# A change to a kernel

A Trainium2 kernel in raw Bass for eight cores. Each change is traced through the code before it is run; then its result is given, and at the end why.

## The inputs

From the reference program:

~~~python
D_MODEL = 1024
BATCH = 8
SEQ = 2048
DEPTH = 2
DEC_BATCH = 128
DEC_SEQ = 8
PAST_LEN = 16384
PAGE_SIZE = 128
N_MIXERS = 2
POOL_WINDOWS = (2, 4, 8, 16)
N_POOL_GROUPS = len(POOL_WINDOWS)
POOL_GROUP = D_MODEL // N_POOL_GROUPS
POOL_BUF = max(POOL_WINDOWS) - 1
CHUNK = 128
D_SGU = D_MODEL
N_SGU_GROUPS = 4
SGU_GROUP = D_SGU // N_SGU_GROUPS
D_FF = 4 * D_MODEL
EPS = 1e-6
N_POOL_LAYERS = (DEPTH + 1) // 2
N_SGU_LAYERS = DEPTH // 2
kernel_name = "pool_sgu_hybrid_decode_step"
def setup_inputs(seed: int = 0) -> dict:
    key = jax.random.key(seed)
    ks = jax.random.split(key, 24)
    f32 = jnp.float32
    nrm = lambda k, s, scale: jax.random.normal(k, s, f32) * scale
    return {
        "x_prompt": nrm(ks[0], (BATCH, SEQ, D_MODEL), 1.0),
        "x_sample": nrm(ks[1], (DEC_BATCH, DEC_SEQ, D_MODEL), 1.0),
        "c_prompt": nrm(ks[2], (BATCH, D_MODEL), 1.0),
        "c_sample": nrm(ks[3], (DEC_BATCH, D_MODEL), 1.0),
        "state_pool": nrm(ks[4], (N_POOL_LAYERS, DEC_BATCH, POOL_BUF, D_MODEL), 1.0),
        "norm_g": 1.0 + nrm(ks[5], (DEPTH, 2, D_MODEL), 0.05),
        "w_ada": nrm(ks[6], (DEPTH, D_MODEL, 6 * D_MODEL), 0.5 * D_MODEL ** -0.5),
        "b_ada": nrm(ks[7], (DEPTH, 6 * D_MODEL), 0.01),
        "w_pool": nrm(ks[8], (N_POOL_LAYERS, N_POOL_GROUPS, POOL_GROUP, POOL_GROUP), POOL_GROUP ** -0.5),
        "pool_scale": 1.0 + nrm(ks[9], (N_POOL_LAYERS, D_MODEL), 0.05),
        "sgu_w_in": nrm(ks[10], (N_SGU_LAYERS, D_MODEL, 2 * D_SGU), D_MODEL ** -0.5),
        "sgu_b_in": nrm(ks[11], (N_SGU_LAYERS, 2 * D_SGU), 0.01),
        "sgu_ln_g": 1.0 + nrm(ks[12], (N_SGU_LAYERS, D_SGU), 0.05),
        "sgu_ln_b": nrm(ks[13], (N_SGU_LAYERS, D_SGU), 0.01),
        "sgu_w_sp": nrm(ks[14], (N_SGU_LAYERS, N_SGU_GROUPS, CHUNK, CHUNK), CHUNK ** -0.5),
        "sgu_b_sp": 1.0 + nrm(ks[15], (N_SGU_LAYERS, N_SGU_GROUPS, CHUNK), 0.05),
        "sgu_w_out": nrm(ks[16], (N_SGU_LAYERS, D_SGU, D_MODEL), D_SGU ** -0.5),
        "mlp_w1": nrm(ks[17], (DEPTH, D_MODEL, D_FF), D_MODEL ** -0.5),
        "mlp_w2": nrm(ks[18], (DEPTH, D_FF, D_MODEL), D_FF ** -0.5),
        "final_g": 1.0 + nrm(ks[19], (D_MODEL,), 0.05),
    }
~~~

## The kernel

This version passes the check below. Parts that the changes do not touch are left out, as marked.

~~~python
import numpy as np
import concourse.bass as bass
import concourse.mybir as mybir
from concourse.bass_utils import run_bass_kernel_spmd
F32 = mybir.dt.float32
BF16 = mybir.dt.bfloat16
ALU = mybir.AluOpType
AF = mybir.ActivationFunctionType
D = 1024
NDC = 8
TP = 2048
TS = 128
T = TP + TS
NSEQ = 17
DFF = 4096
EPS = 1e-6
# ... lines 17 to 23 stand in the diff
        (("ada", 0, 8), 5), (("ada", 0, 9), 0), (("ada", 0, 6), 1), (("ada", 0, 7), 2), (("w1", 0, 0), 4),
        (("ada", 0, 10), 5), (("ada", 0, 11), 0), (("w2", 0, 0), 1), (("w1", 0, 1), 2), (("ada", 0, 0), 5),
        (("ada", 0, 1), 0), (("w2", 0, 1), 3), (("ada", 1, 0), 5), (("ada", 1, 1), 0)]
for _b in range(2, 8):
    _s, _t = ((4, 5), (2, 3))[_b % 2]
# ... lines 29 to 37 stand in the diff
    out = np.zeros((len(PIECES), 128, 4096), np.float32)
    src = {"ada": lambda l, a: w_ada[l][:, a * 512:(a + 1) * 512], "w1": lambda l, a: w1[l][:, a * 512:(a + 1) * 512],
           "w2": lambda l, a: w2[l][a * 512:(a + 1) * 512, :], "inu": lambda l, a: w_in[:, a * 512:(a + 1) * 512],
           "inv": lambda l, a: w_in[:, D + a * 512:D + (a + 1) * 512], "out": lambda l, a: w_out[:, a * 512:(a + 1) * 512],
           "wpool": lambda l, a: w_pool.reshape(1024, 256)}
# ... lines 43 to 55 left out
    def up(self, *key):
        self.n += self.step
        self.book[(self.name,) + key] = self.n
        return self.h
    def at(self, *key):
        if self.book["counted"]:
            return self.book[(self.name,) + key]
        return self.book.get((self.name,) + key, 1)
def last_reader(key):
# ... lines 65 to 70 stand in the diff
    if w == "inv":
        return ("gv", 4, 2, a)
    return ({"inu": "gu", "out": "ot"}[w], 4, a * 4 + 3)
def weave(na, nb):
    j = 0
    for i in range(na):
        yield 0, i
        while j < nb and (j + 1) * na <= (i + 1) * nb:
# ... lines 79 to 85 stand in the diff
ASLOT[0, 0, GS] = ASLOT[0, 0, 4]
for _i, (_b, _g) in enumerate(steps(1)):
    ASLOT[1, _b, _g] = (_i + 2) % 4
def build(book):
    nc = bass.Bass("TRN2", target_bir_lowering=False)
    def din(name, shape):
        return nc.dram_tensor(name, list(shape), F32, kind="ExternalInput")
    def dout(name, shape):
        return nc.dram_tensor(name, list(shape), F32, kind="ExternalOutput")
# ... lines 95 to 109 left out
    o_npsb = dout("npsb_pack", [128, NDC * 128])
    o_vP = dout("vP", [128, D])
    o_vS = dout("vS", [128, D])
    def sb(name, shape, dt):
# ... lines 114 to 123 stand in the diff
    first = sb("first", [128, 128], BF16).ap()
    siluT = sb("siluT", [128, NDC, NSEQ], BF16).ap()
    R1s = sb("R1s", [128, 128], F32).ap()
    zl = sb("zl", [128, NDC, 16], F32).ap()
    Aw = sb("Aw", [128, 16], F32).ap()
# ... lines 129 to 133 left out
    ps = [nc.alloc_psum_tensor("ps%d" % i, [128, 512], F32).ap() for i in range(8)]
# ... lines 135 to 138 left out
    def arB(lo, n):
        return arb[:, lo // 2:lo // 2 + n]
    def bcast(ap, *dims):
        return bass.AP(ap.tensor, ap.offset, [list(ap.ap[0])] + [list(d) for d in dims])
    V0, BIAS, WSPO, BINV, STMP = 16384, 24576, 28672, 30720, 32768
    bias = arF(BIAS, 1024).rearrange("p (c t) -> p c t", t=128)
    wsp = arB(WSPO, 1024).rearrange("p (g k t) -> p g k t", g=4, k=2)
    binv = arB(BINV, 1024)
    PSZ = 528 * 4 * 2
# ... lines 148 to 153 stand in the diff
        base = modT[:, l, v, dc0, 1:2]
        if ndc == 1:
            return bcast(base, [1, 16], [0, 8])
        return bcast(base, [NSEQ, ndc], [1, 16], [0, 8])
    def mcol(l, v, dc):
        return modT[:, l, v, dc, 0:1]
    def hb(g):
        return GR[g][0] + 16 * (g + 1)
    def pv(key, b):
        return ring[SLOT[key]].rearrange("p (a b) -> p a b", b=b)
    def pool_w(kind, k):
        return ring[3].rearrange("p (q a b) -> p q a b", q=2, b=256)[:, kind, k, :]
    def poolsum(g):
        o2 = V0 + (g % 2) * 2 * PSZ
        o4 = o2 + PSZ
        return arB(o2, 4 * 528).rearrange("p (c t) -> p c t", t=528), arB(o4, 4 * 528).rearrange("p (c t) -> p c t", t=528)
    def ubuf(g):
        n = GR[g][1]
# ... lines 172 to 178 stand in the diff
        return hb(g), GR[g][1], 0
    def cols(tag):
        if tag == "ms":
            return TP, 128
# ... lines 183 to 196 left out
    def sig(name):
        return Signal(nc, name, book)
# ... lines 199 to 202 left out
    ring_in = [dma("ring_in%d" % i) for i in range(NRING)]
# ... lines 204 to 207 left out
    v_out = {"P": dma("vP_out"), "S": dma("vS_out")}
    acc = sig("acc")
# ... lines 210 to 217 left out
    hid_d = sig("hidden_done")
# ... lines 219 to 224 left out
    z_d = sig("z_done")
# ... lines 226 to 229 left out
    x_d = sig("x_done")
    st_d = sig("sample_scaled")
    zl_d = sig("zl_done")
    hist_d = sig("hist_done")
    smod_d = sig("sample_mod")
    tab_d = sig("table_done")
    lnst_d = sig("lnst_done")
    vn_d = sig("v_normed")
    mixb_d = sig("mix_biased")
# ... lines 239 to 250 stand in the diff
                pe.wait_ge(was.h, was.at(*k))
# ... lines 252 to 259 stand in the diff
            s = ring_in[SLOT[key]]
            pe.wait_ge(s.h, s.at(key))
        def stat(tag):
            t0, n = cols(tag)
            last = z_d if tag in INBANK else ln_d
            if tag in ("f1", "f0"):
                book[("bank", "st", tag)] = 6
                p = bank(6, y_d, tag, 3 if tag == "f0" else 7)
            elif tag in ("f3", "fr"):
                p = next_bank(("st", tag), y_d, tag, 7)
            elif tag[0] == "f":
                p = bank(NORMBANK, y_d, tag, max(d for d in range(8) if d not in SHARED.get(tag, ())))
            elif tag in INBANK:
                p = bank(NORMBANK, smod_d, "root") if tag == "g4" else bank(NORMBANK, z_d, tag, 3)
            else:
                p = bank(NORMBANK, last, tag)
            if tag in SUMMED:
                pe.wait_ge(add_d.h, add_d.at(tag, 7))
                pe.matmul(p[:, 0:n], ones, sqt[:, 4096:4096 + n], start=True, stop=True).then_inc(acc.up("st", tag), 1)
                return
            if tag == "p0":
                pe.wait_ge(const_d.h, const_d.at("ones"))
            for dc in range(NDC):
                pe.wait_ge(sq_d.h, sq_d.at(tag, dc))
                si = book.get(("sq", tag, dc), 0)
                ins = pe.matmul(p[:, 0:n], ones, sqt[:, si * 512:si * 512 + n], start=(dc == 0), stop=(dc == 7))
            ins.then_inc(acc.up("st", tag), 1)
        def ada(l, a):
# ... lines 288 to 291 left out
                pe.wait_ge(silu_d.h, silu_d.at("c"))
            for jj in range(4):
                for dc in range(NDC):
                    ins = pe.matmul(p[:, jj * 32:jj * 32 + NSEQ], pv(key, 512)[:, dc, jj * 128:(jj + 1) * 128], siluT[:, dc, :],
# ... lines 296 to 303 stand in the diff
            held[b] = None
            for _ in range(k):
                pe.matmul(ps[b], ones, bcast(ones, [0, 4], [1, 128]), start=True, stop=True)
        def pm(g, dco):
            t0, n = GR[g][0], (GR[g][1] if g < 4 else 256)
            c0 = hb(g)
            P2, P4 = poolsum(g)
# ... lines 311 to 328 left out
            if dco == 0:
# ... lines 330 to 332 left out
                else:
                    pe.wait_ge(z_d.h, z_d.at("halo", g - 1))
            if oc == 0:
                pe.wait_ge(z_d.h, z_d.at("p%d" % g, gi))
# ... lines 337 to 340 left out
            for i, (kind, k, ap, nn) in enumerate(lst):
                if g == 0 and oc == 0:
                    pe.wait_ge(poolw_d.h, poolw_d.at(k, kind))
                ins = pe.matmul(p[:, 0:nn], pool_w(kind, k)[:, oc * 128:(oc + 1) * 128], ap, start=(i == 0), stop=(i == len(lst) - 1))
            ins.then_inc(acc.up("pm", g, dco), 1)
        def up(l, b, g, fc):
            key = ("w1", l, b)
            c0, n, a0 = up_cols(l, b, g)
            p = next_bank(("up", l, b, g, fc), relu_d, l, b, g, fc)
            if fc == 0:
                need_piece(key)
                if b == 0 and g == GS:
                    pe.wait_ge(smod_d.h, smod_d.at(0, 1, 2))
                elif b == 0 and l == 1 and g == 4:
                    pe.wait_ge(smod_d.h, smod_d.at(1, 1, 2))
            for dc in range(NDC):
                if b == 0 and fc == 0 and g < GS:
                    if l == 0 and dc % 2:
                        pe.wait_ge(affv_d.h, affv_d.at("m%d" % g, dc))
                    else:
                        pe.wait_ge(affa_d.h, affa_d.at("mn"[l] + "%d" % g, dc))
                ins = pe.matmul(p[:, 0:n], pv(key, 512)[:, dc, fc * 128:(fc + 1) * 128], hT[:, dc, c0:c0 + n],
                                start=(dc == 0), stop=(dc == 7))
            ins.then_inc(acc.up("up", l, b, g, fc), 1)
        def dn(l, b, g, dco, part=None):
            key = ("w2", l, b)
            _, w, a0 = up_cols(l, b, g)
            if part is not None:
                a0, w = ((0, 256), (256, 128))[part]
            name = ("dn", l, b, g, dco) if part is None else ("dn", l, b, g, dco, part)
            if g == GS or (g == 4 and w == 384):
                p = next_bank(name, st_d, *name)
            else:
                p = next_bank(name, x_d, *name)
            if dco == 0:
                need_piece(key)
            av = hidden(l, b, g)
            for fc in range(4):
                if dco == 0:
                    pe.wait_ge(hid_d.h, hid_d.at(l, b, g, fc))
# ... lines 381 to 386 stand in the diff
            dS = arB(DS, 1024).rearrange("p (c t) -> p c t", t=128)
            if hf == 0:
                s = poolw_in
                pe.wait_ge(s.h, s.at("w"))
                pe.wait_ge(hist_d.h, hist_d.at("d", 3))
            for dq in range(4):
                gi, oc = (hf * 4 + dq) // 2, dq % 2
                for cc in range(2):
                    ins = pe.matmul(p[:, dq * 128:(dq + 1) * 128], Ww[:, gi * 2 + cc, oc * 128:(oc + 1) * 128], dS[:, gi * 2 + cc, :],
                                    start=(cc == 0), stop=(cc == 1))
            ins.then_inc(acc.up("sp", hf), 1)
        def tab():
            p = next_bank(("tab",), tab_d, "bias", 7)
            for gi in range(4):
                pe.wait_ge(tab_d.h, tab_d.at("wsp", gi))
                ins = pe.matmul(p[:, gi * 128:(gi + 1) * 128], ones, wsp[:, gi, 0, :], start=True, stop=True)
            ins.then_inc(acc.up("tab"), 1)
        def gu(g, fc):
            key = ("inu", 1, fc // 4)
            t0, n = GR[g]
# ... lines 407 to 409 left out
            for dc in range(NDC):
                if fc == 0:
                    pe.wait_ge(affv_d.h, affv_d.at("g%d" % g, dc))
                    if g == 4 and dc == 0:
                        pe.wait_ge(smod_d.h, smod_d.at(1, 0, 2))
                ins = pe.matmul(p[:, 0:n], pv(key, 512)[:, dc, (fc % 4) * 128:(fc % 4 + 1) * 128], hT[:, dc, hb(g):hb(g) + n],
                                start=(dc == 0), stop=(dc == 7))
            ins.then_inc(acc.up("gu", g, fc), 1)
# ... lines 418 to 429 left out
        def mx(g, cc):
            t0, n = GR[g]
            p = next_bank(("mx", g, cc), uv_d, g, cc)
            for tt in range(n // 128):
# ... lines 434 to 437 left out
                ins = pe.matmul(p[:, tt * 128:(tt + 1) * 128], hT[:, cc, c0:c0 + 128], wsp[:, cc // 2, kk, :], start=True, stop=True)
            ins.then_inc(acc.up("mx", g, cc), 1)
        def ot(g, dco):
# ... lines 441 to 446 left out
            for cc in range(NDC):
                if dco == 0:
                    pe.wait_ge(uv_d.h, uv_d.at(g, cc))
                ins = pe.matmul(p[:, 0:n], pv(key, 512)[:, cc, (dco % 4) * 128:(dco % 4 + 1) * 128], ubuf(g)[:, cc, :],
# ... lines 451 to 490 left out
        for fc in range(4):
# ... lines 492 to 541 left out
        for fc in range(4):
# ... lines 543 to 553 left out
        for b, g in steps(0)[7:]:
            pb, pg = (b, g - 1) if g else (b - 1, 4)
# ... lines 556 to 566 left out
        for kind, i in weave(8, 8):
# ... lines 568 to 594 left out
        for kind, i in weave(8, 4):
# ... lines 596 to 600 left out
        for kind, i in weave(4, 8):
# ... lines 602 to 605 left out
        for g in (2, 3):
            for kind, i in weave(4, 8):
# ... lines 608 to 611 left out
                else:
                    dn(1, 0, g - 2, i)
        for kind, i in weave(4, 16):
            if kind == 0:
                up(1, 0, 4, i)
# ... lines 617 to 648 stand in the diff
    def vslot(who):
        return V0 + 4096 * (VTURN.index(who) % 2)
    def scalar(act):
        slots = [None] * NSQ
        turn = [0]
        def claim(lo, hi, freed, *key):
            done = []
            for i in range(lo, hi):
                if slots[i] is not None and slots[i] not in done:
                    was, k = slots[i]
                    act.wait_ge(was.h, was.at(*k))
                    done.append(slots[i])
                slots[i] = (freed, key)
        def sq(tag, *dcs):
            t0, n = cols(tag)
            kind, g = tag[0], tag[1]
            for dc in dcs:
                if kind == "p":
                    if dc == 0:
                        s = x_in[int(g)]
                        act.wait_ge(s.h, s.at("x"))
                elif tag == "ms":
                    act.wait_ge(x_d.h, x_d.at("sp", dc // 4))
                elif kind == "m":
                    act.wait_ge(x_d.h, x_d.at("pm", int(g), dc))
                elif kind == "n":
# ... lines 675 to 684 stand in the diff
                    claim(2 * si, 2 * si + 2, add_d, tag, dc or 7)
                    if dc == 7:
                        slots[8] = (acc, ("st", tag))
                    o = sqf[:, 512 * si:512 * si + n]
                else:
                    si = turn[0]
                    turn[0] = (si + 1) % NSQ
                    book[("sq", tag, dc)] = si
                    claim(si, si + 1, acc, "st", tag)
                    o = sqt[:, si * 512:si * 512 + n]
                act.activation(out=o, in_=xT[:, dc, t0:t0 + n], func=AF.Square).then_inc(sq_d.up(tag, dc), 1)
        rheld = [None, None]
        def root(tag):
            t0, n = cols(tag)
            p = ps[book.get(("bank", "st", tag), NORMBANK)][:, 0:n]
            act.wait_ge(acc.h, acc.at("st", tag))
            if tag == "p0":
                act.wait_ge(const_d.h, const_d.at("epsd"))
            o = p
            if tag in RBUF:
                ri = RBUF[tag]
                if rheld[ri] is not None:
                    was, k = rheld[ri]
                    act.wait_ge(was.h, was.at(*k))
                rheld[ri] = {"ms": (smod_d, (0, 1, 0)), "n4": (smod_d, (1, 1, 0))}.get(tag, (z_d, (tag, 3)))
                if tag not in SHARED:
                    o = rstd[ri][:, 0:n]
            act.activation(out=o, in_=p, func=AF.Ln, bias=epsd[:, 0:1], scale=1.0).then_inc(ln_d.up(tag), 1)
            act.wait_ge(ln_d.h, ln_d.at(tag))
            if tag in SHARED:
                act.activation(out=rstd[RBUF[tag]][:, 0:n], in_=p, func=AF.Exp, scale=-0.5).then_inc(rootc_d.up(tag), 1)
            act.activation(out=o, in_=o, func=AF.Exp, scale=-0.5).then_inc(root_d.up(tag), 1)
        def aff(tag, *dcs):
# ... lines 718 to 720 left out
            for dc in dcs:
                hs = hT[:, dc, hb(g):hb(g) + n]
                act.wait_ge(z_d.h, z_d.at(tag, dc // 2))
                if g == 0 and dc % 4 == 0:
                    act.wait_ge(mod_d.h, mod_d.at(l, 8 + dc // 4, "gain"))
                    act.wait_ge(mod_d.h, mod_d.at(l, 6 + dc // 4, "sum"))
                act.activation(out=hs, in_=hs, func=AF.Identity, bias=mcol(l, 3, dc), scale=mcol(l, 4, dc)).then_inc(affa_d.up(tag, dc), 1)
        def relu(l, b, g, fc):
# ... lines 729 to 741 stand in the diff
            act.activation(out=av, in_=ps[book.get(("bank", "up", l, b, g, fc), 0)][:, 0:n], func=AF.Relu).then_inc(relu_d.up(l, b, g, fc), 1)
        def hid(l, b, g, fc):
            _, n, a0 = up_cols(l, b, g)
            av = hidden(l, b, g)[:, fc, a0:a0 + n]
            act.wait_ge(relu_d.h, relu_d.at(l, b, g, fc))
            act.activation(out=av, in_=av, func=AF.Square).then_inc(hid_d.up(l, b, g, fc), 1)
        def both(l, b, g, *fcs):
            for fc in fcs:
                relu(l, b, g, fc)
                hid(l, b, g, fc)
        def gelu_u(g, fc):
            n = GR[g][1]
            act.wait_ge(acc.h, acc.at("gu", g, fc))
            if fc == 0:
                act.wait_ge(acc.h, acc.at(*(("dn", 0, 7, 2 + 2 * g, 7) if g < 2 else ("ot", g - 2, 7))))
            act.activation(out=ubuf(g)[:, fc, :], in_=ps[book.get(("bank", "gu", g, fc), 0)][:, 0:n], func=AF.Gelu, bias=vcol(VBU + fc),
                           scale=1.0).then_inc(u_d.up(g, fc), 1)
        def gelu_v(g, tt):
            i = VTURN.index((g, tt))
            for hf in range(2):
                act.wait_ge(acc.h, acc.at("gv", g, tt, hf))
                if hf == 0:
                    if i < 2:
                        act.wait_ge(tab_d.h, tab_d.at("wsp", 3))
                    elif VTURN[i - 2] == "smod":
                        act.wait_ge(smod_d.h, smod_d.at(1, 0, 2))
# ... lines 768 to 771 left out
        def gain(tag, dc):
            t0, n = cols(tag)
            xs = xT[:, dc, t0:t0 + n]
# ... lines 775 to 868 left out
        for fc in range(8):
# ... lines 870 to 896 left out
        for fc in range(4):
# ... lines 898 to 900 left out
        both(1, 0, 2, 0, 1, 2)
        root("n4")
        both(1, 0, 2, 3)
        for fc in range(4):
# ... lines 905 to 937 stand in the diff
        sq("fr", *range(1, 8))
        root("fr")
    def vector(dve):
        pend = [None]
        def z(tag, *ds):
            t0, n = cols(tag)
# ... lines 944 to 947 left out
            for d in ds:
                if d == 0:
                    dve.wait_ge(root_d.h, root_d.at(tag))
                dve.tensor_tensor(out=hT[:, 2 * d:2 * d + 2, c0:c0 + n], in0=xT[:, 2 * d:2 * d + 2, t0:t0 + n],
                                  in1=bcast(R[:, 0:n], [0, 2], [1, n]), op=ALU.mult).then_inc(z_d.up(tag, d), 1)
        def halo(g):
            n = GR[g][1]
            a, b = hb(g) + n - 16, hb(g + 1) - 16
            dve.wait_ge(z_d.h, z_d.at("p%d" % g, 3))
            dve.tensor_copy(out=hT[:, :, b:b + 16], in_=hT[:, :, a:a + 16]).then_inc(z_d.up("halo", g), 1)
        def aff(tag, *dcs):
# ... lines 959 to 961 left out
            for dc in dcs:
                hs = hT[:, dc, hb(g):hb(g) + n]
                dve.wait_ge(z_d.h, z_d.at(tag, dc // 2))
# ... lines 965 to 969 left out
        def psum(g, w):
            n = GR[g][1] if g < 4 else 256
            h0, ext = hb(g) - 16, n + 16
            P2, P4 = poolsum(g)
# ... lines 974 to 1007 left out
        def xpm(g, *dcos):
            t0, n = GR[g][0], (GR[g][1] if g < 4 else 256)
            for dco in dcos:
                xs = xT[:, dco, t0:t0 + n]
# ... lines 1012 to 1019 left out
        def flush():
            if pend[0] is not None:
                done, name, dco, so = pend[0]
                pend[0] = None
                xs = xT[:, dco, TP:T]
                dve.wait_ge(st_d.h, st_d.at(*done))
                dve.tensor_tensor(out=xs, in0=xs, in1=arF(so, 128), op=ALU.add).then_inc(x_d.up(*name), 1)
        def resid(kind, l, vG, dco, g, *rest, part=None):
            name = (kind,) + rest + (g, dco) + (() if part is None else (part,))
            p = ps[book.get(("bank",) + name, 0)]
            t0, n = GR[min(g, 4)]
# ... lines 1031 to 1040 left out
            if part is not None:
                t0, n = ((t0, 256), (t0 + 256, 128))[part]
            dve.wait_ge(acc.h, acc.at(*name))
            if (kind, rest, g) in (("dn", (0, 0), 0), ("ot", (), 0), ("dn", (1, 0), 0)) and dco % 4 == 0:
                dve.wait_ge(mod_d.h, mod_d.at(l, 2 * vG + dco // 4, "sum"))
            if n:
                xs = xT[:, dco, t0:t0 + n]
                dve.scalar_tensor_tensor(out=xs, in0=p[:, 0:n], scalar=mcol(l, vG, dco), in1=xs, op0=ALU.mult,
                                         op1=ALU.add).then_inc(x_d.up(*name), 1)
            if s0 is not None:
# ... lines 1051 to 1053 left out
                if added[i] is not None:
                    dve.wait_ge(x_d.h, x_d.at(*added[i]))
                added[i] = (kind + "s",) + name[1:]
                dve.tensor_tensor(out=arF(so, 128).rearrange("p (b t) -> p b t", t=8), in0=p[:, s0:s0 + 128].rearrange("p (b t) -> p b t", t=8),
                                  in1=mod_bc(l, vG, dco, 1), op=ALU.mult).then_inc(st_d.up(*name), 1)
            flush()
            if s0 is not None:
                pend[0] = (name, (kind + "s",) + name[1:], dco, so)
        def xdn(l, b, g, *dcos, part=None):
            for dco in dcos:
# ... lines 1064 to 1069 stand in the diff
            tmp = arF(off, 1024).rearrange("p (c t) -> p c t", t=128)
            t4 = arF(off, 1024).rearrange("p (c b t) -> p c b t", c=8, t=8)
            if i == 0:
                R = R1s if tag == "g4" else (rstd[RBUF[tag]][:, 0:128] if tag == "ms" else rstd[RBUF[tag]][:, 256:384])
                dve.wait_ge(root_d.h, root_d.at(tag))
                if tag == "g4":
                    dve.wait_ge(smod_d.h, smod_d.at("root"))
# ... lines 1077 to 1079 left out
                dve.tensor_tensor(out=tmp, in0=xT[:, :, TP:T], in1=bcast(R, [0, 8], [1, 128]), op=ALU.mult).then_inc(smod_d.up(l, k, 0), 1)
            elif i == 1:
                dve.wait_ge(smod_d.h, smod_d.at(l, k, 0))
                dve.tensor_tensor(out=t4, in0=t4, in1=mod_bc(l, vA, 0, 8), op=ALU.mult).then_inc(smod_d.up(l, k, 1), 1)
            else:
                dve.wait_ge(smod_d.h, smod_d.at(l, k, 1))
                dve.tensor_tensor(out=hT[:, :, SC:SC + 128].rearrange("p c (b t) -> p c b t", t=8), in0=t4, in1=mod_bc(l, vS, 0, 8),
                                  op=ALU.add).then_inc(smod_d.up(l, k, 2), 1)
# ... lines 1088 to 1094 left out
        def hist(i):
            if i == "x":
                dve.wait_ge(rootc_d.h, rootc_d.at("p4"))
                dve.wait_ge(acc.h, acc.at("pm", 3, 7))
                dve.tensor_tensor(out=h32, in0=xT[:, :, TP:T], in1=bcast(R1s, [0, 8], [1, 128]), op=ALU.mult).then_inc(hist_d.up("x"), 1)
            elif i == "a":
                dve.wait_ge(hist_d.h, hist_d.at("x"))
                dve.tensor_tensor(out=h4, in0=h4, in1=mod_bc(0, 1, 0, 8), op=ALU.mult).then_inc(hist_d.up("a"), 1)
# ... lines 1103 to 1114 left out
                dve.tensor_tensor(out=dSf[:, 0:32, :], in0=Hf[:, 0:32, 15:23], in1=Hf[:, 0:32, 14:22], op=ALU.add).then_inc(hist_d.up("w2"), 1)
# ... lines 1116 to 1130 left out
        def spx():
# ... lines 1132 to 1138 left out
            for hf in range(2):
                t3 = arF(HH + hf * 2048, 512).rearrange("p (c t) -> p c t", t=128)
                xs = xT[:, hf * 4:hf * 4 + 4, TP:T]
                dve.wait_ge(st_d.h, st_d.at("sp", hf))
                dve.tensor_tensor(out=xs, in0=xs, in1=t3, op=ALU.add).then_inc(x_d.up("sp", hf), 1)
        def vtile(g, tt):
            k = TILES.index((g, tt))
            L = lnst[k % 2]
            off = vslot((g, tt))
# ... lines 1148 to 1169 left out
        def mixb(g, cc):
# ... lines 1171 to 1175 left out
            ins = dve.scalar_tensor_tensor(out=p[:, 0:npr].rearrange("p (a b) -> p a b", b=128), in0=p[:, 0:npr].rearrange("p (a b) -> p a b", b=128),
# ... lines 1177 to 1186 left out
            dve.tensor_tensor(out=uv, in0=ps[book.get(("bank", "mx", g, cc), 0)][:, 0:n], in1=uv, op=ALU.mult).then_inc(uv_d.up(g, cc), 1)
# ... lines 1188 to 1192 left out
        def y(tag, *dcs):
            t0, n = cols(tag)
            for dc in dcs:
                xs = xT[:, dc, t0:t0 + n]
                dve.wait_ge(root_d.h, root_d.at(tag))
                dve.scalar_tensor_tensor(out=xs, in0=xs, scalar=vcol(VFG + dc), in1=ps[book.get(("bank", "st", tag), NORMBANK)][:, 0:n], op0=ALU.mult,
                                         op1=ALU.mult).then_inc(y_d.up(tag, dc), 1)
# ... lines 1200 to 1208 left out
                dve.tensor_tensor(out=vh, in0=vh, in1=arF(BINV, 512), op=ALU.add).then_inc(vo_d.up("add", hf, k), 1)
# ... lines 1210 to 1231 left out
        P2, P4 = poolsum(0)
# ... lines 1233 to 1357 left out
        for b, g in steps(0)[7:]:
            pb, pg = (b, g - 1) if g else (b - 1, 4)
# ... lines 1360 to 1406 left out
                            dve.tensor_copy(out=R1s, in_=ps[NORMBANK][:, 256:384]).then_inc(smod_d.up("root"), 1)
# ... lines 1408 to 1447 left out
            vout(1, k, "mul")
        for k in range(2):
            vout(1, k, "add")
        xdn(1, 0, 1, *range(8))
# ... lines 1452 to 1480 stand in the diff
        xdn(1, 7, 3, *range(8), part=1)
        y("f0", 1, 2, 3)
        y("f3", *range(8))
        y("fr", *range(8))
    def gpsimd(pool):
        slot_of = {}
        def load_x(g):
            t0, n = GR[g]
            pool.dma_start(out=xT[:, :, t0:t0 + n], in_=d_xp.ap()[:, 8 * t0:8 * t0 + 8 * n].rearrange("p (c t) -> p c t", t=n)).then_inc(x_in[g].up("x"), 16)
# ... lines 1490 to 1495 stand in the diff
                        pool.wait_ge(acc.h, acc.at("pm", 4, 7))
                    elif was[0] == "wpool":
                        pool.wait_ge(poolw_d.h, poolw_d.at(7, 1))
                    else:
                        pool.wait_ge(acc.h, acc.at(*last_reader(was)))
                slot_of[s] = key
                i = PIECES.index(key)
                if key[0] == "wpool":
                    ins = pool.dma_start(out=ring[s].bitcast(F32), in_=d_wp.ap())
                else:
                    ins = pool.dma_start(out=ring[s], in_=d_wpk.ap()[i])
                ins.then_inc(ring_in[s].up(key), 16)
        def add(tag, *dcs):
            t0, n = cols(tag)
            a = ACCUM[tag]
            fa = sqf[:, 512 * a:512 * a + n]
            for dc in dcs:
# ... lines 1513 to 1517 left out
                if dc == 7:
                    o = sqt[:, 4096:4096 + n]
                    i = SUMMED.index(tag)
                    if i:
                        pool.wait_ge(acc.h, acc.at("st", SUMMED[i - 1]))
                    if tag == "f4":
                        pool.wait_ge(acc.h, acc.at("st", "n4"))
# ... lines 1525 to 1529 left out
        def yp(tag, dc):
            t0, n = cols(tag)
            xs = xT[:, dc, t0:t0 + n]
# ... lines 1533 to 1571 left out
        for dc in (6, 7):
            yp("f2", dc)
        for dc in (4, 5, 6, 7):
            yp("f0", dc)
    def sync(sp):
# ... lines 1577 to 1596 left out
        for k, (o, who) in enumerate(((o_vP, "P"), (o_vS, "S"))):
            sp.dma_start(out=o.ap(), in_=arF(vslot(TILES[15 + k]), 1024)).then_inc(v_out[who].up("v"), 16)
        for tag in ("f4", "f1", "f2", "f0", "f3", "fr"):
            t0, n = cols(tag)
# ... lines 1601 to 1665 left out
        xs = x_sample[16 * i:16 * i + 16].reshape(128, D)
# ... lines 1667 to 1682 left out
        for (t0, n) in GR[:3] + [(GR[3][0], 256), (GR[3][0] + 256, 128), GR[4]]:
# ... lines 1684 to 1694 left out
~~~

## The check

Each version is built for the chip and then run in the instruction-level simulator with its race detector on. The run must end, and the outputs must be finite and agree with the reference within bounds. A version can fail by a data race, a semaphore race, a deadlock, NaN or inf, wrong values, a read of memory that it has not written, or a refusal by the build. The simulator fills memory that was never written with NaN and refuses most reads of bytes that still belong to an earlier tile.

## Change 1, to the kernel above

~~~diff
--- before.py
+++ after.py
@@ -17,7 +17,7 @@
 GR = [(0, 384), (384, 512), (896, 512), (1408, 384), (1792, 384)]
 HW = T + 16 * len(GR)
 SC = 2128
-NRING = 6
+NRING = 7
 NSQ = 9
 GS = 5
 RING = [(("ada", 0, 2), 0), (("ada", 0, 3), 1), (("wpool", 0, 0), 2), (("ada", 0, 4), 3), (("ada", 0, 5), 4),
@@ -29,9 +29,9 @@
     RING += [(("w1", 0, _b), _s), (("w2", 0, _b), _t)]
     RING += [(("ada", 1, _a), 1 - _a % 2) for _a in range(2 * (_b - 1), min(12, 2 * _b))]
 RING += [(("inu", 1, 0), 1), (("inu", 1, 1), 0), (("inv", 1, 0), 4), (("inv", 1, 1), 5), (("out", 1, 0), 2), (("out", 1, 1), 3)]
-for _b in range(8):
-    _s, _t = ((1, 0), (4, 5), (2, 3))[_b % 3]
-    RING += [(("w1", 1, _b), _s), (("w2", 1, _b), _t)]
+RING += [(("w1", 1, 0), 1), (("w2", 1, 0), 0), (("w1", 1, 1), 4), (("w2", 1, 1), 5), (("w2", 1, 2), 2), (("w2", 1, 3), 3),
+         (("w1", 1, 2), 1), (("w1", 1, 3), 6), (("w2", 1, 4), 0), (("w1", 1, 4), 4), (("w2", 1, 5), 5), (("w1", 1, 5), 1),
+         (("w1", 1, 6), 6), (("w2", 1, 6), 2), (("w2", 1, 7), 3), (("w1", 1, 7), 4)]
 PIECES = [k for (k, s) in RING]
 SLOT = dict(RING)
 def pack_pieces(w_ada, w_pool, w_in, w_out, w1, w2):
@@ -65,6 +65,10 @@
     w, l, a = key
     if w == "ada":
         return ("ada", l, a)
+    if w == "w1" and l == 1 and a > 1:
+        return ("up", 1, a, 3, 3)
+    if w == "w2" and l == 1 and a > 1:
+        return ("pr", a // 2, 3, "P4", 3)
     if w in ("w1", "w2"):
         g = GS if (l, a) == (0, 0) else 4
         return ("up", l, a, g, 3) if w == "w1" else ("dn", l, a, g, 7)
@@ -79,7 +83,11 @@
             yield 1, j
             j += 1
 def steps(l):
-    return [(b, g) for b in range(8) for g in ((4, 1, 2, 0, 3) if l == 1 and b == 7 else range(5))]
+    return [(b, g) for b in range((8, 2)[l]) for g in range(5)]
+PAIRS = [(B, g) for B in range(1, 4) for g in ((4, 1, 2, 0, 3) if B == 3 else (4, 0, 1, 2, 3))]
+PRODUCTS = {"P1": (0, 0), "P2": (0, 0), "P6": (0, 1), "P5": (1, 1), "P7": (1, 1), "P3": (0, 1), "P4": (1, 0)}
+OPENS = ("P1", "P2", "P5")
+INA = ("P1", "P6", "P7", "P4")
 ASLOT = {}
 for _i, (_b, _g) in enumerate(steps(0)):
     ASLOT[0, _b, _g] = _i % 4
@@ -114,10 +122,11 @@
         return nc.alloc_sbuf_tensor(name, list(shape), dt)
     xT = sb("xT_sb", [128, NDC, T], F32).ap()
     hT = sb("hT_sb", [128, NDC, HW], BF16).ap()
-    ring = [sb("ring%d" % i, [128, 4096], BF16).ap() for i in range(NRING)]
+    ring = [sb("ring%d" % i, [128, 4096], BF16).ap() for i in range(NRING - 1)]
     arf = sb("arena", [128, 8448], F32).ap()
     sqt = sb("sq", [128, NSQ * 512], BF16).ap()
-    rstd = [sb("rstd%d" % i, [128, 512], F32).ap() for i in range(2)]
+    rst2 = sb("rstd", [128, 1024], F32).ap()
+    rstd = [rst2[:, i * 512:i * 512 + 512] for i in range(2)]
     modT = sb("modT", [128, 2, 6, NDC, NSEQ], F32).ap()
     vecs = sb("vecs_sb", [128, 384], F32).ap()
     ones = sb("ones", [128, 128], BF16).ap()
@@ -148,6 +157,8 @@
     WW, HH, H3, DS = V0, V0 + 4096, V0 + 9984, V0 + 14080
     GX = 6144
     VN, VPS, VBU, VFG, VBA, VLG, VLB, VCT, VRV, VCW = 0, 32, 40, 48, 56, 152, 160, 168, 304, 368
+    ring.append(arB(BIAS, 4096))
+    TSUM = 16384
     def vcol(c, n=1):
         return vecs[:, c:c + n]
     def mod_bc(l, v, dc0, ndc):
@@ -172,7 +183,40 @@
         return arB(8192 * (g % 2), 8 * n).rearrange("p (f t) -> p f t", t=n)
     def hidden(l, b, g):
         n = GR[min(g, 4)][1]
-        return arB(4096 * ASLOT[l, b, g], 4 * n).rearrange("p (f t) -> p f t", t=n)
+        if l == 1 and b > 1:
+            off = 8192 * (PAIRS.index((b // 2, g)) % 2) + 8 * n * (b % 2)
+        else:
+            off = 4096 * ASLOT[l, b, g]
+        return arB(off, 4 * n).rearrange("p (f t) -> p f t", t=n)
+    def half(g):
+        return (256 if g == 4 else GR[g][1]) // 2
+    def hq(B, g, k, t):
+        return hidden(1, 2 * B + k, g)[:, :, t * half(g):(t + 1) * half(g)]
+    def tsum(g, i):
+        return arB(TSUM + 2048 * (i - 2), 4 * half(g)).rearrange("p (f t) -> p f t", t=half(g))
+    def wq(B, m, k):
+        return pv(("w2", 1, 2 * B + k), 1024)[:, :, m * 512:(m + 1) * 512]
+    def wsum(B, i):
+        if B == 3:
+            return {1: wq(2, 0, 0), 2: wq(2, 0, 1), 3: wq(2, 1, 0), 4: wq(2, 1, 1)}[i]
+        flat = {1: sqt[:, 0:2048], 2: sqt[:, 2048:4096], 4: rst2.bitcast(BF16)}
+        return wq(B, 1, 0) if i == 3 else flat[i].rearrange("p (f c) -> p f c", c=512)
+    def factors(B, g, p):
+        if p == "P1":
+            return wq(B, 0, 0), hq(B, g, 0, 0)
+        if p == "P2":
+            return wq(B, 0, 1), hq(B, g, 1, 0)
+        if p == "P3":
+            return wsum(B, 4), hq(B, g, 1, 1)
+        if p == "P4":
+            return wq(B, 1, 1), tsum(g, 4)
+        if p == "P5":
+            return wsum(B, 1), hq(B, g, 0, 1)
+        if p == "P6":
+            return wsum(B, 2), tsum(g, 2)
+        return wsum(B, 3), tsum(g, 3)
+    def prbank(p, r):
+        return (0 if p in INA else 2) + r // 2, 256 * (r % 2)
     def up_cols(l, b, g):
         if (l, b) == (0, 0) and g >= 4:
             return (hb(4), 256, 0) if g == 4 else (SC, 128, 256)
@@ -239,12 +283,15 @@
     uv_d = sig("uv_done")
     vo_d = sig("v_scaled")
     y_d = sig("y_done")
+    t_d = sig("hidden_summed")
+    ws_d = sig("weights_summed")
     add_d = sig("squares_added")
     lnr_d = sig("ln_root")
     yp_d = sig("y_pool")
     def tensor(pe):
         held = [None] * 8
-        turn, nturn = [0], [7]
+        turn, rota = [0], [list(range(7))]
+        read = {}
         def bank(b, freed, *key):
             if held[b] is not None:
                 was, k = held[b]
@@ -252,8 +299,8 @@
             held[b] = (freed, key)
             return ps[b]
         def next_bank(name, freed, *key):
-            b = turn[0]
-            turn[0] = (b + 1) % nturn[0]
+            b = rota[0][turn[0] % len(rota[0])]
+            turn[0] += 1
             book[("bank",) + name] = b
             return bank(b, freed, *key)
         def need_piece(key):
@@ -296,8 +343,8 @@
                                     start=(dc == 0), stop=(dc == 7))
             ins.then_inc(acc.up(*key), 1)
         def busy(k):
-            b = turn[0]
-            turn[0] = (b + 1) % 7
+            b = rota[0][turn[0] % len(rota[0])]
+            turn[0] += 1
             if held[b] is not None:
                 was, kk = held[b]
                 pe.wait_ge(was.h, was.at(*kk))
@@ -381,6 +428,48 @@
                 ins = pe.matmul(p[:, 0:w], pv(key, 1024)[:, fc, dco * 128:(dco + 1) * 128], av[:, fc, a0:a0 + w],
                                 start=(fc == 0), stop=(fc == 3))
             ins.then_inc(acc.up(*name), 1)
+        def dn2(name, freed, B, g, dco, a0, w):
+            p = next_bank(name, freed, *name)
+            for k in range(2):
+                key = ("w2", 1, 2 * B + k)
+                if dco == 0:
+                    need_piece(key)
+                    pe.wait_ge(hid_d.h, hid_d.at(1, 2 * B + k, g, 3))
+                for fc in range(4):
+                    ins = pe.matmul(p[:, 0:w], pv(key, 1024)[:, fc, dco * 128:(dco + 1) * 128], hidden(1, 2 * B + k, g)[:, fc, a0:a0 + w],
+                                    start=(k == 0 and fc == 0), stop=(k == 1 and fc == 3))
+            ins.then_inc(acc.up(*name), 1)
+        def ds(B, dco):
+            dn2(("ds", B, GS, dco), st_d, B, 4, dco, 256, 128)
+        def pr(B, g, p):
+            n = half(g)
+            W, H = factors(B, g, p)
+            need_piece(("w2", 1, 2 * B))
+            need_piece(("w2", 1, 2 * B + 1))
+            if p in ("P1", "P2", "P3"):
+                pe.wait_ge(hid_d.h, hid_d.at(1, 2 * B + (p != "P1"), g, 3))
+            if p in ("P3", "P5", "P6", "P7"):
+                pe.wait_ge(ws_d.h, ws_d.at(B, {"P3": 4, "P5": 1, "P6": 2, "P7": 3}[p]))
+            if p in ("P4", "P5", "P6", "P7"):
+                pe.wait_ge(t_d.h, t_d.at(B, g, {"P4": 4, "P5": 1, "P6": 2, "P7": 3}[p]))
+            for r in range(4):
+                b, c = prbank(p, r)
+                if held[b] is not None:
+                    was, k = held[b]
+                    pe.wait_ge(was.h, was.at(*k))
+                    held[b] = None
+                side = (p in INA, r)
+                if side in read:
+                    pe.wait_ge(x_d.h, x_d.at(*read[side]))
+                read[side] = ("pr", B, g, p, r)
+                for fc in range(4):
+                    ins = pe.matmul(ps[b][:, c:c + n], W[:, fc, r * 128:(r + 1) * 128], H[:, fc, :],
+                                    start=(p in OPENS and fc == 0), stop=(fc == 3))
+                ins.then_inc(acc.up("pr", B, g, p, r), 1)
+        def close_pr():
+            for p in ("P4", "P3"):
+                for r in (1, 3):
+                    held[prbank(p, r)[0]] = (x_d, read[p in INA, r])
         def sp(hf):
             p = next_bank(("sp", hf), st_d, "sp", hf)
             Ww = arB(WW, 2048).rearrange("p (a b) -> p a b", b=256)
@@ -617,32 +706,58 @@
             else:
                 dn(1, 0, 2 + i // 8, i % 8)
         prev = (0, 4)
-        for b, g in steps(1)[5:-1]:
-            if (b, g) == (7, 4):
-                turn[0], nturn[0] = turn[0] % 6, 6
+        for b, g in steps(1)[5:]:
             for kind, i in weave(4, 8):
                 if kind == 0:
                     up(1, b, g, i)
-                    if b == 7 and (g, i) in ((2, 2), (0, 1)):
-                        stat({2: "f4", 0: "f1"}[g])
                 else:
                     dn(1, prev[0], prev[1], i)
             prev = (b, g)
-        up(1, 7, 3, 0)
-        for d in range(8):
-            dn(1, 7, 0, d)
-            if d == 2:
-                stat("f2")
-        for fc in range(1, 4):
-            up(1, 7, 3, fc)
+        for B, g in PAIRS[:-1]:
+            if PAIRS.index((B, g)) == 1:
+                rota[0] = [4, 5, 6, 7]
+            if (B, g) == (3, 1):
+                rota[0] = [4, 5]
+            if prev == (1, 4) and (B, g) == PAIRS[0]:
+                for kind, i in weave(8, 8):
+                    if kind == 0:
+                        up(1, 2 * B + i // 4, g, i % 4)
+                    else:
+                        dn(1, 1, 4, i)
+            else:
+                PB, pg = prev
+                nds = 8 if pg == 4 else 0
+                for kind, i in weave(8, 7 + nds):
+                    if kind == 0:
+                        up(1, 2 * B + i // 4, g, i % 4)
+                        if B == 3 and (g, i) in ((0, 2), (0, 3)):
+                            if i == 2:
+                                stat("f4")
+                    elif i < nds:
+                        ds(PB, i)
+                    else:
+                        pr(PB, pg, list(PRODUCTS)[i - nds])
+            prev = (B, g)
+        for i in range(4):
+            up(1, 6, 3, i)
+            if i == 1:
+                stat("f1")
+            for j in (2 * i, 2 * i + 1):
+                if j < 7:
+                    pr(3, 0, list(PRODUCTS)[j])
+        close_pr()
+        stat("f2")
+        for i in range(4):
+            up(1, 7, 3, i)
+        rota[0] = [0, 1, 2, 3, 4, 5]
         stat("f0")
         for d in range(8):
-            dn(1, 7, 3, d, 0)
+            dn2(("dn", 1, 7, 3, d, 0), x_d, 3, 3, d, 0, 256)
         for d in range(6):
-            dn(1, 7, 3, d, 1)
+            dn2(("dn", 1, 7, 3, d, 1), x_d, 3, 3, d, 256, 128)
         stat("f3")
-        dn(1, 7, 3, 6, 1)
-        dn(1, 7, 3, 7, 1)
+        for d in (6, 7):
+            dn2(("dn", 1, 7, 3, d, 1), x_d, 3, 3, d, 256, 128)
         stat("fr")
     TILES = [(g, tt) for g in range(5) for tt in range(GR[g][1] // 128)]
     VTURN = TILES[:14] + ["smod"] + TILES[14:]
@@ -675,10 +790,14 @@
                     act.wait_ge(x_d.h, x_d.at("ots" if g == "4" else "ot", int(g), dc))
                 elif tag in ("f3", "fr"):
                     act.wait_ge(x_d.h, x_d.at("dn", 1, 7, 3, dc, "3r".index(g)))
+                elif kind == "f":
+                    act.wait_ge(x_d.h, x_d.at("pr", 3, int(g), "P3" if dc < 4 else "P4", dc % 4))
+                    if g == "4":
+                        act.wait_ge(x_d.h, x_d.at("dss", 3, GS, dc))
                 elif g == "4":
-                    act.wait_ge(x_d.h, x_d.at("dns", int(kind == "f"), 7, 4, dc))
+                    act.wait_ge(x_d.h, x_d.at("dns", 0, 7, 4, dc))
                 else:
-                    act.wait_ge(x_d.h, x_d.at("dn", int(kind == "f"), 7, int(g), dc))
+                    act.wait_ge(x_d.h, x_d.at("dn", 0, 7, int(g), dc))
                 if tag in SUMMED:
                     a = ACCUM[tag]
                     si = a if dc == 0 else (a + 1 + (dc - 1) % 3) % 4
@@ -729,13 +848,19 @@
             _, n, a0 = up_cols(l, b, g)
             av = hidden(l, b, g)[:, fc, a0:a0 + n]
             act.wait_ge(acc.h, acc.at("up", l, b, g, fc))
-            i = steps(l).index((b, min(g, 4)))
+            if l == 1 and b > 1:
+                i = -1
+                if fc == 0 and b % 2 == 0:
+                    j = PAIRS.index((b // 2, g))
+                    act.wait_ge(acc.h, acc.at(*(("pr",) + PAIRS[j - 2] + ("P4", 3) if j > 1 else ("dn", 1, 1, 2 + 2 * j, 7))))
+            else:
+                i = steps(l).index((b, min(g, 4)))
             if fc == 0 and i >= 4:
                 pb, pg = steps(l)[i - 4]
                 act.wait_ge(acc.h, acc.at("dn", l, pb, pg, 7))
                 if (l, pb, pg) == (0, 0, 4):
                     act.wait_ge(acc.h, acc.at("dn", 0, 0, GS, 7))
-            elif fc == 0 and l == 1:
+            elif fc == 0 and l == 1 and i >= 0:
                 act.wait_ge(acc.h, acc.at("ot", 3 if i < 2 else 4, 7))
                 if i == 3:
                     act.wait_ge(vo_d.h, vo_d.at("mul", 1, 1))
@@ -905,33 +1030,35 @@
             both(1, 0, 3, fc)
             aff("n4", 2 * fc, 2 * fc + 1)
         both(1, 0, 4, *range(4))
-        for b, g in steps(1)[5:-1]:
-            for fc in range(4):
-                both(1, b, g, fc)
-                if b == 7 and (g, fc) in ((2, 2), (0, 1)):
-                    root({2: "f4", 0: "f1"}[g])
-                if b == 7 and g != 4:
-                    sq({1: "f4", 2: "f1", 0: "f2"}[g], 2 * fc, 2 * fc + 1)
+        for b, g in steps(1)[5:]:
+            both(1, b, g, *range(4))
+        for B, g in PAIRS[:-1]:
+            for i in range(8):
+                both(1, 2 * B + i // 4, g, i % 4)
+                if B == 3 and g in (2, 0):
+                    sq({2: "f4", 0: "f1"}[g], i)
+                if B == 3 and (g, i) == (0, 2):
+                    root("f4")
+        for i in range(4):
+            both(1, 6, 3, i)
+            if i == 1:
+                root("f1")
+        sq("f2", *range(8))
+        both(1, 7, 3, 0)
+        root("f2")
         gain("f2", 6)
-        relu(1, 7, 3, 0)
+        both(1, 7, 3, 1)
         gain("f2", 7)
-        hid(1, 7, 3, 0)
-        sq("f0", 0)
-        root("f2")
-        sq("f0", 1, 2, 3, 4)
+        sq("f0", 0, 1, 2)
+        both(1, 7, 3, 2)
+        sq("f0", 3, 4, 5)
+        both(1, 7, 3, 3)
+        sq("f0", 6, 7)
         gain("f0", 4)
-        sq("f0", 5, 6)
         gain("f0", 5)
-        relu(1, 7, 3, 1)
-        sq("f0", 7)
-        hid(1, 7, 3, 1)
-        relu(1, 7, 3, 2)
+        root("f0")
         gain("f0", 6)
-        hid(1, 7, 3, 2)
-        relu(1, 7, 3, 3)
         gain("f0", 7)
-        hid(1, 7, 3, 3)
-        root("f0")
         sq("f3", *range(8))
         sq("fr", 0)
         root("f3")
@@ -1064,6 +1191,70 @@
                 resid("dn", l, 5, dco, g, l, b, part=part)
             if g >= 4 and dcos[-1] == 7:
                 flush()
+        def tq(B, g):
+            j = PAIRS.index((B, g))
+            for k in range(2):
+                dve.wait_ge(hid_d.h, hid_d.at(1, 2 * B + k, g, 3))
+            if j == 0:
+                for who in ("P", "S"):
+                    dve.wait_ge(v_out[who].h, v_out[who].at("v"))
+            def freed(p):
+                if j:
+                    dve.wait_ge(acc.h, acc.at("pr", *PAIRS[j - 1], p, 3))
+            B11, B12, B21, B22 = hq(B, g, 0, 0), hq(B, g, 0, 1), hq(B, g, 1, 0), hq(B, g, 1, 1)
+            freed("P7")
+            dve.tensor_tensor(out=tsum(g, 3), in0=B22, in1=B12, op=ALU.subtract).then_inc(t_d.up(B, g, 3), 1)
+            dve.wait_ge(t_d.h, t_d.at(B, g, 3))
+            dve.tensor_tensor(out=B12, in0=B12, in1=B11, op=ALU.subtract).then_inc(t_d.up(B, g, 1), 1)
+            freed("P6")
+            dve.wait_ge(t_d.h, t_d.at(B, g, 1))
+            dve.tensor_tensor(out=tsum(g, 2), in0=B22, in1=B12, op=ALU.subtract).then_inc(t_d.up(B, g, 2), 1)
+            freed("P4")
+            dve.wait_ge(t_d.h, t_d.at(B, g, 2))
+            dve.tensor_tensor(out=tsum(g, 4), in0=B21, in1=tsum(g, 2), op=ALU.subtract).then_inc(t_d.up(B, g, 4), 1)
+        def wsq(B, i):
+            for k in range(2):
+                s = ring_in[SLOT["w2", 1, 2 * B + k]]
+                dve.wait_ge(s.h, s.at(("w2", 1, 2 * B + k)))
+            if B == 1 and i == 1:
+                dve.wait_ge(acc.h, acc.at("st", "n4"))
+            if B == 1 and i == 4:
+                dve.wait_ge(smod_d.h, smod_d.at(1, 1, 0))
+                dve.wait_ge(z_d.h, z_d.at("n4", 3))
+            if B == 2 and i != 3:
+                dve.wait_ge(acc.h, acc.at("pr", 1, 3, {1: "P5", 2: "P6", 4: "P3"}[i], 3))
+            if B == 3:
+                dve.wait_ge(acc.h, acc.at("pr", 2, 3, {1: "P1", 2: "P2", 3: "P7", 4: "P4"}[i], 3))
+            if B < 3 and i == 3:
+                dve.wait_ge(acc.h, acc.at("ds", B, GS, 7))
+            if i == 1:
+                a, b, op = wq(B, 1, 0), wq(B, 1, 1), ALU.add
+            elif i == 2:
+                dve.wait_ge(ws_d.h, ws_d.at(B, 1))
+                a, b, op = wsum(B, 1), wq(B, 0, 0), ALU.subtract
+            elif i == 3:
+                dve.wait_ge(ws_d.h, ws_d.at(B, 1))
+                a, b, op = wq(B, 0, 0), wq(B, 1, 0), ALU.subtract
+            else:
+                dve.wait_ge(ws_d.h, ws_d.at(B, 2))
+                a, b, op = wq(B, 0, 1), wsum(B, 2), ALU.subtract
+            dve.tensor_tensor(out=wsum(B, i), in0=a, in1=b, op=op).then_inc(ws_d.up(B, i), 1)
+        def xpr(B, g, p):
+            n, (m, t) = half(g), PRODUCTS[p]
+            t0 = GR[g][0] + t * n
+            for r in range(4):
+                b, c = prbank(p, r)
+                dco = 4 * m + r
+                xs = xT[:, dco, t0:t0 + n]
+                dve.wait_ge(acc.h, acc.at("pr", B, g, p, r))
+                if p in ("P2", "P3", "P7"):
+                    dve.wait_ge(x_d.h, x_d.at("pr", B, g, {"P2": "P1", "P3": "P6", "P7": "P5"}[p], r))
+                dve.scalar_tensor_tensor(out=xs, in0=ps[b][:, c:c + n], scalar=mcol(1, 5, dco), in1=xs, op0=ALU.mult,
+                                         op1=ALU.add).then_inc(x_d.up("pr", B, g, p, r), 1)
+        def xds(B):
+            for dco in range(8):
+                resid("ds", 1, 5, dco, GS, B)
+            flush()
         def smod(l, k, i):
             tag, off = {(0, 1): ("ms", V0), (1, 0): ("g4", vslot("smod")), (1, 1): ("n4", BIAS)}[l, k]
             vA, vS = (1, 0) if k == 0 else (4, 3)
@@ -1452,29 +1643,30 @@
         for g in (2, 3):
             xdn(1, 0, g, *range(8))
         prev = (0, 4)
-        for b, g in steps(1)[5:-1]:
+        for b, g in steps(1)[5:]:
             for d in range(8):
                 xdn(1, prev[0], prev[1], d)
-                if b == 7 and g == 2:
-                    if d == 3:
-                        y("f4", 0, 1)
-                    if d == 5:
-                        y("f4", 2, 3, 4)
-                    if d == 7:
-                        y("f4", 5, 6, 7)
-                if b == 7 and g == 0:
-                    if d == 3:
-                        y("f1", 0, 1)
-                    if d in (4, 5, 6, 7):
-                        y("f1", d - 2)
+                if (b, g) == (1, 2) and d in (1, 3, 5):
+                    wsq(1, {1: 1, 3: 2, 5: 4}[d])
             prev = (b, g)
-        y("f1", 6)
-        xdn(1, 7, 0, 0, 1)
-        y("f1", 7)
-        xdn(1, 7, 0, 2, 3, 4)
-        y("f2", 0)
-        xdn(1, 7, 0, 5, 6, 7)
-        y("f2", 1, 2, 3, 4, 5)
+        xdn(1, 1, 4, *range(8))
+        for B, g in PAIRS[:-1]:
+            tq(B, g)
+            if g == 4:
+                xds(B)
+                if B < 3:
+                    wsq(B, 3)
+            for p in PRODUCTS:
+                xpr(B, g, p)
+                if g == 3 and B == 1 and p in ("P7", "P3", "P4"):
+                    wsq(2, {"P7": 1, "P3": 2, "P4": 4}[p])
+                if g == 3 and B == 2 and p in ("P5", "P7", "P3", "P4"):
+                    wsq(3, {"P5": 1, "P7": 2, "P3": 3, "P4": 4}[p])
+                if (B, g) == (3, 2) and p in ("P7", "P3"):
+                    y("f4", *((0, 1, 2, 3) if p == "P7" else (4, 5, 6, 7)))
+                if (B, g) == (3, 0) and p in ("P7", "P3"):
+                    y("f1", *((0, 1, 2, 3) if p == "P7" else (4, 5, 6, 7)))
+        y("f2", *range(6))
         xdn(1, 7, 3, 0, 1, 2, part=0)
         y("f0", 0)
         xdn(1, 7, 3, 3, 4, 5, 6, 7, part=0)
@@ -1490,6 +1682,10 @@
         def load(*keys):
             for key in keys:
                 s = SLOT[key]
+                if key == ("w1", 1, 3):
+                    pool.wait_ge(smod_d.h, smod_d.at(1, 1, 2))
+                    pool.wait_ge(vo_d.h, vo_d.at("add", 1, 1))
+                    pool.wait_ge(acc.h, acc.at("mx", 4, 7))
                 if s in slot_of:
                     was = slot_of[s]
                     if key == ("w2", 0, 1):
~~~

### Trace

1. Hunks in order.
- `NRING` 6 to 7; layer-1 MLP pieces get new slots, `w1` 3 and 6 in slot 6.
- `last_reader`: `("up",1,a,3,3)` and `("pr",a//2,3,"P4",3)`.
- `steps(1)` shortened to b 0..1; `PAIRS`, `PRODUCTS`, `OPENS`, `INA` added.
- `ring` allocates six buffers and appends `arB(BIAS, 4096)`; `rstd` becomes two views of `rst2`.
- `hidden` offsets for b>1; helpers `half`, `hq`, `tsum`, `wq`, `wsum`, `factors`, `prbank`.
- Signals `t_d`, `ws_d`; the bank turn becomes a list `rota`.
- `dn2`, `ds`, `pr`, `close_pr` on TensorE; banks 0..3 for `pr`.
- New schedule, new square and relu waits, new ScalarE tail.
- VectorE `tq`, `wsq`, `xpr`, `xds`; new tail.
- GpSimd waits before loading `("w1",1,3)`.

2. Arena space. `arB(24576, 4096)` is elements 12288 to 16384 of 8448*2 = 16896, so it fits. `tsum` for i=2..4 starts at bytes 16384, 18432, 20480; with half 256 each holds 4*256*2 = 2048 bytes, ending at 22528, below 24576. `hidden` for n=512, odd b, odd pair: 8192 + 4096 = 12288, plus 4096 bytes ends at 16384. The three areas do not overlap.

3. Slot 6 covers `bias`, `wsp`, `binv` and the n4 temporary. Who still reads them? Before `("w1",1,3)` the pool waits for `smod_d.at(1,1,2)`, for `vo_d.at("add",1,1)` and for `acc.at("mx",4,7)`. These cover the n4 temporary, the last printed `binv` reader and the last matmul with `wsp`. The bias reader `mixb` is in lines left out; `n4` comes after the layer's out-projection, which reads the mixed products. This closes on the printed waits.

4. Algebra. `tq` makes T3=B22-B12, T1=B12-B11 in place, T2=B22-T1, T4=B21-T2. `wsq` makes S1=A21+A22, S2=S1-A11, S3=A11-A21, S4=A12-S2. Needed: C11=P1+P2, C12=P1+P6+P5+P3, C22=P1+P6+P7+P5, C21=P1+P6+P7+P4 with this sign of T4. `PRODUCTS` sends P1 and P2 to (0,0), P6 and P3 to (0,1), P5 and P7 to (1,1), P4 to (1,0). The scheme is right provided that the A side of PSUM holds the running sum P1, P1+P6, P1+P6+P7, P1+P6+P7+P4 and the B side holds P2, then P5, then P5+P3. PSUM must keep a sum across separate products.

5. Do the overwritten operands outlive their readers? B12 becomes T1 before P5, and only P5 takes `hq(B,g,0,1)`. S3 overwrites A21 in `wq(B,1,0)` for B<3, after S1, which read it, and after `acc.at("ds", B, GS, 7)`, the last plain use of that weight. For B=3 the sums go into the weights of B=2, each after the (2,3) product that reads it: P1, P2, P7, P4. Slots of w2 4 and 5 (0 and 5) receive no later load. Closes.

6. PSUM regions. `prbank(p, r)` gives A side r=0 bank 0 column 0, r=1 bank 0 column 256, r=2 bank 1 column 0, r=3 bank 1 column 256; the B side is the same in banks 2 and 3. With n=128, 192 or 256, the two halves fit one 2 KiB bank. Two accumulation groups therefore share each bank on all four quadrants.

7. Are the sums kept? The flag is `start=(p in OPENS and fc == 0)`, for every r. The Trainium skill's PSUM page says that a matmul with the first flag clears the written bits of the whole 2 KiB bank on the quadrants it writes, and that a later matmul without it overwrites where the bit is clear. First trip, pair (1,4), n=128:
- P1 r=0, fc=0: start clears bank 0, sets bits of columns 0..127; fc 1..3 add.
- P1 r=1, fc=0: start clears bank 0 again, columns 0..127 included, and sets 256..383. The data of r=0 stay, so VectorE still reads a right P1.
- P1 r=2, r=3: the same in bank 1.
- P6 r=0, fc=0: no start; bits of columns 0..127 are clear, so it overwrites P1. fc 1..3 add. Bank 0 columns 0..127 now hold P6, not P1+P6.
- P6 r=1: bits set, so P1+P6 is right.

8. Does anything between put the bits back? `pr` P2 writes banks 2 and 3. `ds` and `up` go through `next_bank`; `rota[0] = [4, 5, 6, 7]` is set at the second pair, and any write there would carry its own start. The waits in `pr` order accesses only; ScalarE and VectorE writes do not change bits. Nothing restores columns 0..127.

9. Follow it out. `xpr(B, g, "P6")` adds the bank times the gain into `xT` for dco 0..3, so dco 0 and 2 lose P1 in their second token half. P7 and P4 then add onto P6 only, so dco 4 and 6 lose P1 in both halves. On the B side, P5 r=1's start clears P5 r=0, so P3 r=0 overwrites P5, and dco 0 and 2 lose P5 too. P1 is a full quarter-block product, the same size as the result. A middle trip (2,1), n=256, repeats it with columns 0..255. The last `pr` trip (3,0) repeats it, so every group except (3,3) under `dn2` is hit. The values stay finite.

10. Bank sharing between engines. TensorE issues P1 r=1 into bank 0 straight after P1 r=0; `xpr` waits for `acc.at("pr", B, g, p, 0)` and reads bank 0 columns 0..127. `read[side]` holds TensorE only for the same r. Nothing orders that write against that read in bank 0; the columns are disjoint but the same page treats the bank and quadrant as the unit. By the printed lines this is a possible bank conflict, dependent on timing and on whether the race detector works by bank. On bytes, the waits on `x_d` order each column range.

11. Deadlock check. `pr` for the third and later products waits on `x_d` of the earlier one on its side; `xpr` runs in `PRODUCTS` order, the order TensorE issues. `relu` for pair j waits on pair j-2's P4, issued during pair j-1. `freed` in `tq` waits on products of pair j-1, issued during pair j's `up` weave. No cycle is seen.

12. Legality: `tensor_tensor` bf16 in SBUF and `scalar_tensor_tensor` with one PSUM input are allowed forms.

13. Weighing. On a chip, by the PSUM page, the lost partial sums in steps 7 to 9 occur on every schedule, in most of the final hidden columns, and stay finite. The bank conflict of step 10 is a second fault that timing or the detector's granularity decides. The forecast is wrong values, because the second start in each shared bank clears the first half's bits.

Verdict before the run: it gives wrong values (chance of passing: 13 in 100).

### Result

The version failed with a data race.

~~~text
PsumBankConflict: PSUM bank conflict (core 0): DVE READ(ps0) and the earlier PE WRITE(ps0) both use PSUM bank 0, partitions 0-31, and nothing orders them: the earlier instruction is PE instruction #5710 and engine DVE is only synchronized with PE instructions through #5706.
Prior Instruction I-7358 :  PE Matmult out=[dt.float32@ps0_set+256:[[512, 128], [1, 128]]] in=[dt.bfloat16@arena_set+1152:[[16896, 128], [1, 128]], dt.bfloat16@ring2_set+3200:[[4096, 128], [1, 128]]] start_tensor_calc=False stop_tensor_calc=True tile_size=(128, 128) tile_position=(0, 0)  update:S[acc]++1
Current Instruction I-15750 : DVE TensorScalarPtr out=[dt.float32@xT_sb_set+1792:[[17408, 128], [1, 128]]] in=[dt.float32@ps0_set:[[512, 128], [1, 128]], dt.float32@modT_set+1496:[[1632, 128], [1, 1]], dt.float32@xT_sb_set+1792:[[17408, 128], [1, 128]]] op0=AluOpType.mult reverse0=False op1=AluOpType.add reverse1=False apply_transpose=False is_tensor_scalar_addr=False is_scalar_tensor_tensor=True is_tensor_tensor_scan=False negate_second_output=False  update:S[x_done]++1
~~~

## Why change 1 failed

Another version passed the same check. Against the failing version:

~~~diff
--- before.py
+++ after.py
@@ -87,6 +87,7 @@
 PAIRS = [(B, g) for B in range(1, 4) for g in ((4, 1, 2, 0, 3) if B == 3 else (4, 0, 1, 2, 3))]
 PRODUCTS = {"P1": (0, 0), "P2": (0, 0), "P6": (0, 1), "P5": (1, 1), "P7": (1, 1), "P3": (0, 1), "P4": (1, 0)}
 OPENS = ("P1", "P2", "P5")
+CLOSES = ("P2", "P3", "P4")
 INA = ("P1", "P6", "P7", "P4")
 ASLOT = {}
 for _i, (_b, _g) in enumerate(steps(0)):
@@ -458,18 +459,17 @@
                     was, k = held[b]
                     pe.wait_ge(was.h, was.at(*k))
                     held[b] = None
-                side = (p in INA, r)
-                if side in read:
-                    pe.wait_ge(x_d.h, x_d.at(*read[side]))
-                read[side] = ("pr", B, g, p, r)
+                if r % 2 == 0 and b in read:
+                    pe.wait_ge(x_d.h, x_d.at(*read[b]))
+                read[b] = ("pr", B, g, p, r)
                 for fc in range(4):
                     ins = pe.matmul(ps[b][:, c:c + n], W[:, fc, r * 128:(r + 1) * 128], H[:, fc, :],
-                                    start=(p in OPENS and fc == 0), stop=(fc == 3))
+                                    start=(p in OPENS and r % 2 == 0 and fc == 0),
+                                    stop=(p in CLOSES and r % 2 == 1 and fc == 3), skip_group_check=True)
                 ins.then_inc(acc.up("pr", B, g, p, r), 1)
         def close_pr():
-            for p in ("P4", "P3"):
-                for r in (1, 3):
-                    held[prbank(p, r)[0]] = (x_d, read[p in INA, r])
+            for b in range(4):
+                held[b] = (x_d, read[b])
         def sp(hf):
             p = next_bank(("sp", hf), st_d, "sp", hf)
             Ww = arB(WW, 2048).rearrange("p (a b) -> p a b", b=256)
@@ -730,9 +730,8 @@
                 for kind, i in weave(8, 7 + nds):
                     if kind == 0:
                         up(1, 2 * B + i // 4, g, i % 4)
-                        if B == 3 and (g, i) in ((0, 2), (0, 3)):
-                            if i == 2:
-                                stat("f4")
+                        if B == 3 and (g, i) == (0, 2):
+                            stat("f4")
                     elif i < nds:
                         ds(PB, i)
                     else:
@@ -1246,7 +1245,7 @@
                 b, c = prbank(p, r)
                 dco = 4 * m + r
                 xs = xT[:, dco, t0:t0 + n]
-                dve.wait_ge(acc.h, acc.at("pr", B, g, p, r))
+                dve.wait_ge(acc.h, acc.at("pr", B, g, p, r + 1 - r % 2))
                 if p in ("P2", "P3", "P7"):
                     dve.wait_ge(x_d.h, x_d.at("pr", B, g, {"P2": "P1", "P3": "P6", "P7": "P5"}[p], r))
                 dve.scalar_tensor_tensor(out=xs, in0=ps[b][:, c:c + n], scalar=mcol(1, 5, dco), in1=xs, op0=ALU.mult,
~~~

The message pairs a PE matmul writing `ps0_set+256` without a start with a VectorE read of `ps0` columns 0..127, added into dco 0 (`xT_sb_set+1792`, 128 columns from token 1792, so g=4; the first such pair is (1,4)). Its operand `arena_set+1152` is fc=3 (3 times 384) of `hq(1, 4, 0, 0)`, the B11 half that P1 takes; `ring2_set+3200` is slot 2, `w2` 2, fc=3 (3072) plus column 128: `wq(1, 0, 0)`. Hence P1, r=1.

`prbank` puts r=0 and r=1 in one bank. `xpr` waits only for `acc.at("pr", B, g, p, r)`, so it may read r=0 while PE writes r=1. PE waits on `read[side]`, which names the same r of the previous product and holds nothing back here. DVE is synchronized through PE #5706; the write is #5710, four matmuls later, one r.

The rule is the message's and the PSUM page's: two engines must be ordered per bank and quadrant, not per address.

The repair makes `xpr` wait for `r + 1 - r % 2`, the last r that this product writes in the bank, and makes PE wait, at even r, for `read[b]`, the bank's last read. That orders both directions, a cure. On a chip the overlap raises `PSUM_COLLISION` and corrupts reads, by that page; not run there.

The start fault is separate: the repair opens only at `r % 2 == 0`.

The trace in hindsight. Step 10 found the reported pair exactly: P1 r=1 written into bank 0 while `xpr` reads r=0. It then left open "whether the race detector works by bank", although the PSUM page it relied on orders engines by bank and quadrant. Step 13 ranked it below the values. The printed code settled it: `xpr` waits for `acc.at("pr", B, g, p, r)` alone, and P1 r=1 in the first pair has no `read[side]` wait. The missing order holds on every schedule and is met at the first pair, before any output is compared.

Steps 7 to 9 name a second fault, start at every r, which the PSUM page supports; its effect was not run. Step 13's "most of the final hidden columns" is too much if it counts dco blocks: step 9 itself lists dco 0, 2, 4 and 6, four of eight. The passing version does not have it: only `r % 2 == 0` starts.

Step 10's close, "On bytes, the waits on `x_d` order each column range", is true but is not the unit that matters.

To carry over. When a change puts two matmul outputs into halves of one PSUM bank, check that each engine's waits cover the whole bank in both directions, and, where a later matmul without start is to add onto them, that only the first output opens it with start. Rank an unordered bank pair at its first use above wrong values found at the end.
